# A change to a kernel

A Trainium2 kernel in Tile. Each change is traced through the code before it is run; then its result is given, and at the end why.

## The inputs

From the reference program:

~~~python
D_MODEL = 1024
BATCH = 1
SEQ = 1024
DEPTH = 1
EPS = 1e-6
CHUNK = 64
GLA_HEADS = 4
GLA_DK = 128
GLA_DV = 256
GLA_QK = GLA_HEADS * GLA_DK
GLA_V = GLA_HEADS * GLA_DV
GLA_GATE_RANK = 16
GLA_GATE_TEMP = 16.0
RET_HEADS = 4
RET_DK = 256
RET_DV = 512
RET_QK = RET_HEADS * RET_DK
RET_V = RET_HEADS * RET_DV
ROPE_BASE = 10000.0
IN_SPLITS = (GLA_QK, GLA_QK, GLA_V, GLA_V, GLA_GATE_RANK, RET_QK, RET_QK, RET_V, RET_V, D_MODEL, D_MODEL)
D_IN = sum(IN_SPLITS)
N_GROUPS = 4
EXPERTS_PER_GROUP = 8
N_EXPERTS = N_GROUPS * EXPERTS_PER_GROUP
TOP_K_IN_GROUP = 2
EXPERT_HIDDEN = 512
EXPERT_BLOCK = 128
kernel_name = "hybrid_gla_retnet_hmoe_block"
_drawn_inputs = setup_inputs
def setup_inputs(seed: int = 0) -> dict:
    key = jax.random.key(seed)
    ks = jax.random.split(key, 24)
    f32 = jnp.float32
    def nrm(k, shape, scale):
        return jax.random.normal(k, shape, f32) * scale
    x = jax.random.normal(ks[0], (BATCH, SEQ, D_MODEL), f32)
    offsets = jax.random.randint(ks[1], (BATCH, 1), 0, 512)
    positions = (jnp.arange(SEQ, dtype=jnp.int32)[None, :] + offsets).astype(jnp.int32)
    return {
        "x": x,
        "positions": positions,
        "norm_mix_w": 1.0 + nrm(ks[2], (DEPTH, D_MODEL), 0.02),
        "w_in": nrm(ks[3], (DEPTH, D_MODEL, D_IN), D_MODEL ** -0.5),
        "gla_gk_up": nrm(ks[4], (DEPTH, GLA_GATE_RANK, GLA_QK), GLA_GATE_RANK ** -0.5),
        "gla_gk_bias": nrm(ks[5], (DEPTH, GLA_QK), 0.1),
        "gla_norm_w": 1.0 + nrm(ks[6], (DEPTH, GLA_DV), 0.02),
        "w_branch_gla": nrm(ks[7], (DEPTH, GLA_V, D_MODEL), GLA_V ** -0.5),
        "ret_norm_w": 1.0 + nrm(ks[8], (DEPTH, RET_V), 0.02),
        "w_branch_ret": nrm(ks[9], (DEPTH, RET_V, D_MODEL), RET_V ** -0.5),
        "w_out": nrm(ks[10], (DEPTH, D_MODEL, D_MODEL), D_MODEL ** -0.5),
        "norm_ffn_w": 1.0 + nrm(ks[11], (DEPTH, D_MODEL), 0.02),
        "router_group_w": nrm(ks[12], (DEPTH, D_MODEL, N_GROUPS), D_MODEL ** -0.5),
        "router_group_b": nrm(ks[13], (DEPTH, N_GROUPS), 0.01),
        "router_expert_w": nrm(ks[14], (DEPTH, N_GROUPS, D_MODEL, EXPERTS_PER_GROUP), D_MODEL ** -0.5),
        "router_expert_b": nrm(ks[15], (DEPTH, N_GROUPS, EXPERTS_PER_GROUP), 0.01),
        "expert_w_gate": nrm(ks[16], (DEPTH, N_EXPERTS, D_MODEL, EXPERT_HIDDEN), D_MODEL ** -0.5),
        "expert_w_up": nrm(ks[17], (DEPTH, N_EXPERTS, D_MODEL, EXPERT_HIDDEN), D_MODEL ** -0.5),
        "expert_w_down": nrm(ks[18], (DEPTH, N_EXPERTS, EXPERT_HIDDEN, D_MODEL), EXPERT_HIDDEN ** -0.5),
        "norm_final_w": 1.0 + nrm(ks[19], (D_MODEL,), 0.02),
    }
def setup_inputs(seed=0):
    import zlib
    import numpy as np
    out = dict(_drawn_inputs(seed))
    spreads = {}
    factors = {'gla_norm_w': 11.023,
     'ret_norm_w': 13.012,
     'router_group_b': 20.84,
     'router_expert_b': 15.628,
     'norm_final_w': 8.027,
     'norm_ffn_w': 3.246}
    for name, (base, spread) in spreads.items():
        noise = np.random.default_rng([zlib.crc32(name.encode()), seed]).standard_normal(out[name].shape)
        drawn = base * np.exp(spread * noise) if base else spread * noise
        out[name] = __import__('jax').numpy.asarray(drawn.astype(out[name].dtype))
    for name, factor in factors.items():
        out[name] = (out[name] * factor).astype(out[name].dtype)
    return out
~~~

## The kernel

This version passes the check below. Parts that the changes do not touch are left out, as marked.

~~~python
import numpy as np
import concourse.bass as bass
import concourse.tile as tile
from concourse import mybir
from concourse.bass import ds
import concourse._compat as _compat
def _warn_once_fixed(msg, *args, **kwargs):
    kwargs.pop("level", None)
_compat.warn_once_per_call_stack = _warn_once_fixed
_compat.log.warn_once_per_call_stack = _warn_once_fixed
bass.log.warn_once_per_call_stack = _warn_once_fixed
F32 = mybir.dt.float32
F32R = mybir.dt.float32r
BF16 = mybir.dt.bfloat16
I32 = mybir.dt.int32
AF = mybir.ActivationFunctionType
OP = mybir.AluOpType
AX = mybir.AxisListType
EPS = 1e-6
D = 1024
SEQ = 1024
HALF = 512
NEXP = 32
OFF_GQ, OFF_GK, OFF_GV, OFF_GG, OFF_GD = 0, 512, 1024, 2048, 3072
OFF_RQ, OFF_RK, OFF_RV, OFF_RG = 3088, 4112, 5136, 7184
OFF_MA, OFF_MB = 9232, 10256
GUARD = -60.0
BIG = 3.0e38
NSLOT = 36
NRAW = 5
CAP = 112
_COLS = {}
_W = 0
# ... lines 34 to 37 left out
CONST_W = _W
def _const_table():
    t = np.zeros((128, CONST_W), np.float32)
    def put(name, a):
        o, w = _COLS[name]
        t[:, o:o + w] = np.asarray(a, np.float64).reshape(128, w).astype(np.float32)
# ... lines 44 to 61 left out
TWO_PI = (6.283203125, -1.7818063497543335e-05, 2.430840251310684e-10)
PI = float(np.float32(np.pi))
STEPS = []
def STEP(tc, name):
    STEPS.append((tc.nc.next_id(), name))
def hybrid_block(tc, a, out, dbg=None):
    nc = tc.nc
    ACT, DVE, PE, POOL, SP = nc.scalar, nc.vector, nc.tensor, nc.gpsimd, nc.sync
# ... lines 70 to 88 left out
    consts = top.enter_context(tc.tile_pool(name="consts", bufs=1))
    psum = top.enter_context(tc.tile_pool(name="psum", bufs=8, space=bass.MemoryType.PSUM))
    wraw = top.enter_context(tc.tile_pool(name="wraw", bufs=2))
    wsp = top.enter_context(tc.tile_pool(name="wsp", bufs=2))
    small = top.enter_context(tc.tile_pool(name="small", bufs=2))
    def bank(shape=(128, 512), dt=F32):
        return psum.tile(list(shape), dt, name="bank", tag="bank")
    def rsqrt(dst, src, n, p=128):
        t = small.tile([128, 16], I32, name="rs_i", tag="rs_i")[:p, :n]
        y = small.tile([128, 16], F32, name="rs_y", tag="rs_y")[:p, :n]
        b = small.tile([128, 16], F32, name="rs_b", tag="rs_b")[:p, :n]
        DVE.tensor_scalar(t, src.bitcast(I32), 1, None, op0=OP.logical_shift_right)
        DVE.tensor_scalar(y.bitcast(I32), t, -1, 0x5f3759df, op0=OP.mult, op1=OP.add)
        for i in range(3):
            DVE.tensor_mul(b, y, y)
            DVE.scalar_tensor_tensor(b, b, -0.5, src, op0=OP.mult, op1=OP.mult)
            DVE.scalar_tensor_tensor(dst if i == 2 else y, b, 1.5, y, op0=OP.add, op1=OP.mult)
    def split(hi, lo, src, scale=None):
        if scale is None:
            ACT.copy(hi, src)
            DVE.tensor_sub(lo, src, hi.bitcast(F32))
        else:
            ACT.activation(hi, src, AF.Copy, scale=scale)
            DVE.scalar_tensor_tensor(lo, src, scale, hi.bitcast(F32), op0=OP.mult, op1=OP.subtract)
    class Acc:
        def __init__(self, ps, n):
            self.ps, self.n, self.i = ps, n, 0
        def add(self, lh, ll, rh, rl):
            for l, r in ((lh, rh), (lh, rl), (ll, rh)):
                PE.matmul(self.ps, l, r, start=self.i == 0, stop=self.i == 3 * self.n - 1)
                self.i += 1
    def load_w(src, kt, n, swap=False):
        raw = wraw.tile([128, kt, n], F32, name="w_raw", tag="w_raw")
        SP.dma_start(raw, src)
        if swap:
            hi = wsp.tile([128, kt, 2, n // 2], F32R, name="w_hi", tag="w_hi")
            lo = wsp.tile([128, kt, 2, n // 2], F32R, name="w_lo", tag="w_lo")
# ... lines 126 to 129 left out
        else:
            hi = wsp.tile([128, kt, n], F32R, name="w_hi", tag="w_hi")
            lo = wsp.tile([128, kt, n], F32R, name="w_lo", tag="w_lo")
# ... lines 133 to 136 left out
    ypool = top.enter_context(tc.tile_pool(name="ypool", bufs=8))
    rsm = top.enter_context(tc.tile_pool(name="rsm", bufs=1))
    upool = top.enter_context(tc.tile_pool(name="upool", bufs=4))
    mixers = contextlib.ExitStack()
    trig = mixers.enter_context(tc.tile_pool(name="trig", bufs=1))
    slots = mixers.enter_context(tc.tile_pool(name="slots", bufs=NSLOT))
    def slot(shape=(128, 512), dt=F32):
        return slots.tile(list(shape), dt, name="slot", tag="slot")
# ... lines 145 to 147 left out
    ct = consts.tile([128, CONST_W], F32, name="ct")
    SP.dma_start(ct, a["consts"])
    def C(name):
        o, w = _COLS[name]
        return ct[:, o:o + w]
# ... lines 153 to 158 left out
    def column(eng, name, src, n):
        t = consts.tile([128, n], F32, name=name)
        eng.dma_start(t, src.rearrange("(n p) -> p n", p=128))
        return t
    nmix = column(SP, "nmix", a["norm_mix_w"][0], 8)
    gkb = column(POOL, "gkb", a["gla_gk_bias"][0], 4)
    gku = consts.tile([16, 512], F32, name="gku")
# ... lines 166 to 169 left out
    wr = consts.tile([128, 8, 36], F32, name="wr")
# ... lines 171 to 173 left out
    rb = consts.tile([128, 36], F32, name="rb")
# ... lines 175 to 178 left out
    strict_b = consts.tile([128, 128], BF16, name="strict_b")
    DVE.tensor_copy(strict_b, C("strict"))
    ones_b = consts.tile([128, 128], BF16, name="ones_b")
    DVE.memset(ones_b, 1.0)
    s_gla = consts.tile([128, 4, 256], F32, name="s_gla")
    E_all = consts.tile([128, 2, 8, 32], F32, name="E_all")
    rk_all = consts.tile([128, 8, 2], F32, name="rk_all")
    rows_v = consts.tile([128, 8, 2, 2], F32, name="rows_v")
    DVE.tensor_copy(rows_v[:, :, :, 0], desth)
    DVE.tensor_copy(rows_v[:, :, :, 1], destl)
    wts_v = consts.tile([128, 8, 2, 3], BF16, name="wts_v")
    rows_b = consts.tile([128, 8, 2, 2, 32], BF16, name="rows_b")
    wts_b = consts.tile([128, 8, 2, 3, 32], BF16, name="wts_b")
    avs = consts.tile([128, 8, 2, CAP], BF16, name="avs")
    base = consts.tile([128, 32], F32, name="base")
    DVE.memset(base, 0.0)
    flag_i = consts.tile([1, 2], I32, name="flag_i")
# ... lines 196 to 198 left out
    def sq_sum(dst, src, cols):
        j = small.tile([128, 512], BF16, name="junk", tag="junk")[:src.shape[0], :cols]
        ACT.activation(j, src, AF.Square, accum_out=dst)
    def rms_tail(rstd, s2, n, p=128):
        ss = small.tile([128, 16], F32, name="ss")
        DVE.tensor_add(ss[:p, :n], s2[:p, :n, 0], s2[:p, :n, 1])
        DVE.tensor_scalar(ss[:p, :n], ss[:p, :n], 1.0 / D, EPS, op0=OP.mult, op1=OP.add)
        rsqrt(rstd[:p, :n], ss[:p, :n], n, p)
    class Half:
        def __init__(self, half):
            self.half, self.tok0 = half, HALF * half
            self.kept = {}
            self.x = x_t[:, 4 * half:4 * half + 4, :]
        def load_x(self):
            if self.half == 0:
                self.xn = x0
                return
            self.xn = [[slot(), slot()] for t in range(4)]
            for t in range(4):
                for c in range(2):
                    SP.dma_start(self.xn[t][c], self.x[:, t, 512 * c:512 * c + 512])
        def norm_x(self, t):
            s2 = small.tile([128, 4, 2], F32, name="s2")
            rstd = small.tile([128, 16], F32, name="rstd")
            for c in range(2):
                sq_sum(s2[:, 0, c:c + 1], self.xn[t][c], 512)
            rms_tail(rstd, s2, 1)
            for c in range(2):
                DVE.tensor_scalar(self.xn[t][c], self.xn[t][c], rstd[:, 0:1], None, op0=OP.mult)
        def turn_tile(self, ps, k, t):
            PE.transpose(ps[:, 128 * t:128 * t + 128], self.xn[t][k // 4][:, 128 * (k % 4):128 * (k % 4) + 128], ident)
        def turn_out(self, ps, k):
            if k % 4 == 0:
                self.ut = [upool.tile([128, 4, HALF], F32R, name=n, tag="big") for n in ("uh", "ul")]
            hi, lo = (z[:, k % 4, :] for z in self.ut)
            split(hi, lo, ps, nmix[:, k:k + 1])
            self.uh.append(hi)
            self.ul.append(lo)
        def start_x(self):
            self.uh, self.ul = [], []
            banks = [bank() for k in range(8)]
            for t in range(4):
                self.norm_x(t)
                for k in range(8):
                    self.turn_tile(banks[k], k, t)
            for k in range(8):
                self.turn_out(banks[k], k)
        def turn_x(self):
            self.uh, self.ul = [], []
            for k in range(8):
                ps = bank()
                for t in range(4):
                    self.turn_tile(ps, k, t)
                self.turn_out(ps, k)
        def feat(self, w, c0):
            ps = bank()
            acc = Acc(ps, 8)
            for k in range(8):
                acc.add(w[0][:, k, c0:c0 + 128], w[1][:, k, c0:c0 + 128], self.uh[k], self.ul[k])
            return ps
        def toks(self, w, part, accs):
            if part == 0:
                accs[:] = [Acc(bank(), 8) for t in range(4)]
            for t in range(4):
                for k in range(4):
                    s = slice(128 * t, 128 * t + 128)
                    accs[t].add(self.uh[4 * part + k][:, s], self.ul[4 * part + k][:, s], w[0][:, k, :], w[1][:, k, :])
        def gate(self, w, i, c, keep=False):
            for j in range(2):
                ps = self.feat(w, 128 * j)
                s = slot()
                ACT.activation(s, ps, AF.Sigmoid)
                if keep:
                    self.kept[2 * c + j] = s
                else:
                    SP.dma_start(sm_d[i][:, 2 * c + j, :], s)
        def decay_in(self, w):
            ps = self.feat(w, 0)
            self.gd = slot((16, 512))
            ACT.copy(self.gd, ps[0:16, :])
        def decay_a(self):
            self.la, self.es = [], []
            for h in range(4):
                ps = bank()
                PE.matmul(ps, gku[:, 128 * h:128 * h + 128], self.gd, start=True, stop=True)
                l, e = slot(), slot()
                DVE.tensor_scalar(l, ps, gkb[:, h:h + 1], 0.0, op0=OP.add, op1=OP.min)
                ACT.activation(e, ps, AF.Abs, bias=gkb[:, h:h + 1])
                self.la.append(l)
                self.es.append(e)
            for h in range(4):
                ACT.activation(self.es[h], self.es[h], AF.Exp, scale=-1.0)
        def decay_b(self):
            self.mn = small.tile([128, 4], F32, name="mn")
            for h in range(4):
                e, l = self.es[h], self.la[h]
                ACT.activation(e, e, AF.Ln, bias=1.0)
                DVE.tensor_sub(l, l, e)
                SP.dma_start(la_d[:, h, :], l)
                DVE.tensor_tensor_scan(e, C("reset"), l, 0.0, op0=OP.mult, op1=OP.add)
                DVE.tensor_reduce(self.mn[:, h:h + 1], e.rearrange("p (c i) -> p c i", c=4)[:, :, 127], axis=AX.X, op=OP.min)
        def decay_c(self):
            self.ep, self.en = [], []
            self.el = small.tile([128, 4, 4], F32, name="el")
# ... lines 303 to 310 left out
            mn1 = small.tile([128, 1], F32, name="mn1")
            DVE.tensor_reduce(mn1, self.mn, axis=AX.X, op=OP.min)
            self.mn1 = mn1
        def decay_d(self):
            ps = bank()
            PE.transpose(ps[0:1, 0:128], self.mn1, ident)
            mn2 = small.tile([1, 2], F32, name="mn2")
            DVE.tensor_reduce(mn2[:, 0:1], ps[0:1, 0:128], axis=AX.X, op=OP.min)
            DVE.tensor_scalar(mn2[:, 1:2], mn2[:, 0:1], 16.0 * GUARD, None, op0=OP.is_lt)
            DVE.tensor_copy(flag_i[:, self.half:self.half + 1], mn2[:, 1:2])
        def gla_q(self, w, pair):
            self.qt = []
            for j in range(2):
                ps = self.feat(w, 128 * j)
                q = self.ep[2 * pair + j]
                DVE.scalar_tensor_tensor(q, ps, 128.0 ** -0.5, q, op0=OP.mult, op1=OP.mult)
                self.qt.append(q)
        def gla_k(self, w, pair):
            self.kt = []
            for j in range(2):
                ps = self.feat(w, 128 * j)
                k = self.en[2 * pair + j]
                DVE.tensor_mul(k, ps, k)
                self.kt.append(k)
        def gla_v(self, w, part):
            if part == 0:
                self.accs = []
            self.toks(w, part, self.accs)
            if part == 1:
                self.v = []
                for t in range(4):
                    s = slot((128, 2, 256))
                    ACT.copy(s.rearrange("p j d -> p (j d)"), self.accs[t].ps)
                    self.v.append(s)
        def gla_g(self, w, part, pair):
            if part == 0:
                self.accs = []
            self.toks(w, part, self.accs)
            if part == 1:
                self.gg = getattr(self, "gg", {})
                for t in range(4):
                    s = slot((128, 2, 256))
                    ACT.activation(s.rearrange("p j d -> p (j d)"), self.accs[t].ps, AF.Silu)
                    self.gg[pair, t] = s
        def gla_scores(self):
            self.sc, self.kk = [], []
            for j in range(2):
                q, k = self.qt[j], self.kt[j]
                ps = bank((128, 4, 128))
                for c in range(4):
                    PE.matmul(ps[:, c, :], k[:, 128 * c:128 * c + 128], q[:, 128 * c:128 * c + 128], start=True, stop=True)
                sc = slot((128, 4, 128))
                DVE.tensor_mul(sc, ps, mask[:, None, :].broadcast_to([128, 4, 128]))
# ... lines 364 to 370 left out
        def gla_chunk(self, c, pair):
            half = self.half
            first = half == 0 and c == 0
            last = half == 1 and c == 3
            self.og = getattr(self, "og", {})
            po = bank((128, 2, 256))
            so = slot((128, 2, 256))
            self.og[pair, c] = so
            for j in range(2):
                h = 2 * pair + j
                vc = self.v[c][:, j, :]
                PE.matmul(po[:, j, :], self.sc[j][:, c, :], vc, start=True, stop=first)
                if not first:
                    PE.matmul(po[:, j, :], self.qt[j][:, 128 * c:128 * c + 128], s_gla[:, h, :], start=False, stop=True)
                if not last:
                    pu = bank((128, 256))
                    PE.matmul(pu, self.kk[j][:, c, :], vc, start=True, stop=True)
                    el = self.el[:, h, c:c + 1]
                    if first:
                        DVE.tensor_scalar(s_gla[:, h, :], pu, el, None, op0=OP.mult)
                    else:
                        tmp = small.tile([128, 256], F32, name="s_tmp", tag="s_tmp")
                        DVE.tensor_add(tmp, pu, s_gla[:, h, :])
                        DVE.tensor_scalar(s_gla[:, h, :], tmp, el, None, op0=OP.mult)
            ACT.copy(so, po)
        def gla_exact(self):
            half = self.half
            flag = nc.values_load(flag_i[0:1, half:half + 1], min_val=0, max_val=1)
            with tc.If(flag > 0):
                ones = small.tile([128, 1], F32, name="ones_f")
                DVE.memset(ones, 1.0)
                def room(dt=F32):
                    return ypool.tile([128, HALF], dt, name="yb", tag="yb")
                def feats(c0):
                    ps = bank()
                    for k in range(8):
                        w, u = room(), room()
                        SP.dma_start(w[:, :128], w_in[:, k, c0:c0 + 128])
                        DVE.tensor_add(u, self.uh[k].bitcast(F32), self.ul[k].bitcast(F32))
                        PE.matmul(ps, w[:, :128], u, start=k == 0, stop=k == 7)
                    return ps
                for h in range(4):
                    q, k, al = room(), room(), room()
# ... lines 414 to 422 left out
                    with tc.For_i(0, 256, n) as i:
                        s0 = small.tile([128, n], F32, name="s0")
# ... lines 425 to 428 left out
                        s1 = small.tile([128, n], F32, name="s1")
                        ps = bank((128, 4, n))
                        for u in range(n):
                            vb, kv = room(), room()
                            SP.dma_start(vb, vt_d[ds(i + (256 * h + u), 1), :].broadcast_to([128, HALF]))
                            DVE.tensor_mul(kv, k, vb)
                            DVE.tensor_tensor_scan(vb, al, kv, s0[:, u:u + 1], op0=OP.mult, op1=OP.add)
                            DVE.tensor_copy(s1[:, u:u + 1], vb[:, HALF - 1:HALF])
                            DVE.tensor_mul(kv, vb, q)
                            for t in range(4):
                                PE.matmul(ps[:, t, u:u + 1], kv[:, 128 * t:128 * t + 128], ones, start=True, stop=True)
                        ob = small.tile([128, 4, n], F32, name="ob")
                        ACT.copy(ob, ps)
# ... lines 442 to 448 left out
        def gla_norm(self, pair):
            ss = small.tile([128, 16], F32, name="ss")[:, :8]
            rstd = small.tile([128, 16], F32, name="rstd")[:, :8]
            for t in range(4):
                for j in range(2):
                    sq_sum(ss[:, 2 * t + j:2 * t + j + 1], self.og[pair, t][:, j, :], 256)
            DVE.tensor_scalar(ss, ss, 1.0 / 256, EPS, op0=OP.mult, op1=OP.add)
            rsqrt(rstd, ss, 8)
            for t in range(4):
                for j in range(2):
                    o = self.og[pair, t][:, j, :]
                    DVE.scalar_tensor_tensor(o, o, rstd[:, 2 * t + j:2 * t + j + 1], self.gg[pair, t][:, j, :],
                                             op0=OP.mult, op1=OP.mult)
        def gla_turn(self, pair):
            if pair == 0:
                self.gh, self.gl = [], []
            for j in range(2):
                for f in range(2):
                    ps = bank()
                    for t in range(4):
                        PE.transpose(ps[:, 128 * t:128 * t + 128], self.og[pair, t][:, j, 128 * f:128 * f + 128], ident)
                    hi, lo = slot(dt=F32R), slot(dt=F32R)
                    split(hi, lo, ps, gnw[:, f:f + 1])
                    self.gh.append(hi)
                    self.gl.append(lo)
        def gla_y(self, w, c):
            for j in range(2):
                s = slot()
                SP.dma_start(s, sm_d[0][:, 2 * c + j, :])
                ps = bank()
                acc = Acc(ps, 8)
                for k in range(8):
                    acc.add(w[0][:, k, 128 * j:128 * j + 128], w[1][:, k, 128 * j:128 * j + 128], self.gh[k], self.gl[k])
                DVE.tensor_mul(s, s, ps)
                SP.dma_start(ma_d[:, 2 * c + j, :], s)
        def angles(self):
# ... lines 485 to 488 left out
            DVE.tensor_copy(n_, pos_i)
            DVE.tensor_scalar(ang, n_, C("theta"), None, op0=OP.mult)
            MG = 1.5 * 2.0 ** 23
            DVE.tensor_scalar(n_, ang, 1.0 / (2.0 * np.pi), MG, op0=OP.mult, op1=OP.add)
            DVE.tensor_scalar(n_, n_, MG, None, op0=OP.subtract)
            DVE.tensor_scalar(nh, n_, MG * 2048, None, op0=OP.add)
            DVE.tensor_scalar(nh, nh, MG * 2048, None, op0=OP.subtract)
            DVE.tensor_sub(nl, n_, nh)
            for i, c in enumerate(TWO_PI[:2]):
                DVE.scalar_tensor_tensor(r, nh, -c, ang if i == 0 else r, op0=OP.mult, op1=OP.add)
                DVE.scalar_tensor_tensor(r, nl, -c, r, op0=OP.mult, op1=OP.add)
            DVE.scalar_tensor_tensor(r, n_, -TWO_PI[2], r, op0=OP.mult, op1=OP.add)
            self.sin = trig.tile([128, HALF], F32, name="sin_t")
            self.cos = trig.tile([128, HALF], F32, name="cos_t")
            def wrap(z, tmp):
                DVE.tensor_scalar(tmp, z, PI, -2.0 * np.pi, op0=OP.is_gt, op1=OP.mult)
                DVE.tensor_add(z, z, tmp)
            wrap(r, ang)
            DVE.tensor_scalar(ang, r, -PI, 2.0 * np.pi, op0=OP.is_lt, op1=OP.mult)
            DVE.tensor_add(r, r, ang)
            DVE.tensor_scalar(r, r, PI, -PI, op0=OP.min, op1=OP.max)
# ... lines 510 to 514 left out
        def rotary(self, w):
            pe, po = self.feat(w, 0), self.feat(w, 128)
            res = []
            for p0, p1, op in ((pe, po, OP.subtract), (po, pe, OP.add)):
                t0, t1 = slot(), slot()
                DVE.tensor_mul(t0, p0, self.cos)
                DVE.tensor_mul(t1, p1, self.sin)
                DVE.tensor_tensor(t0, t0, t1, op=op)
                hi, lo = slot(dt=F32R), slot(dt=F32R)
                split(hi, lo, t0)
                res.append((t0, hi, lo))
            return res
        def ret_k(self, w):
            self.kr = self.rotary(w)
        def ret_q(self, w):
            self.qr = self.rotary(w)
        def ret_kturn(self):
            self.kh, self.kl = [], []
            for j2 in range(2):
                ps = bank((128, 2, 256))
                for j in range(2):
                    for two in range(2):
                        c0 = 128 * (2 * j2 + j)
                        PE.transpose(ps[:, j, 128 * two:128 * two + 128], self.kr[two][0][:, c0:c0 + 128], ident)
                hi, lo = slot((128, 2, 256), F32R), slot((128, 2, 256), F32R)
                split(hi, lo, ps)
                self.kh += [hi[:, 0], hi[:, 1]]
                self.kl += [lo[:, 0], lo[:, 1]]
        def ret_scores(self):
            self.ph, self.pl = [], []
            for j in range(4):
# ... lines 546 to 548 left out
                acc = Acc(ps[:, :512 - i0], 2)
                s = slice(128 * j, 128 * j + 128)
                for two in range(2):
                    _, khi, klo = self.kr[two]
# ... lines 553 to 556 left out
                dg = small.tile([128, 128], F32, name="diag", tag="diag")
# ... lines 558 to 563 left out
        def ret_v(self, w, part, h):
            if part == 0:
                self.accs = []
            self.toks(w, part, self.accs)
            if part == 1:
                self.vh = [slot(dt=F32R) for _ in range(4)]
                self.vl = [slot(dt=F32R) for _ in range(4)]
                for t in range(4):
                    split(self.vh[t], self.vl[t], self.accs[t].ps, gneg[:, h, t:t + 1])
        def ret_g(self, w, part, h):
            if part == 0:
                self.accs = []
            self.toks(w, part, self.accs)
            if part == 1:
                self.sg = [slot() for _ in range(4)]
                for t in range(4):
                    ACT.activation(self.sg[t], self.accs[t].ps, AF.Silu)
        def ret_state(self, h):
            gam = 1.0 - 2.0 ** (-5.0 - h)
            if self.half == 0:
                for two in range(2):
                    ps = bank()
                    acc = Acc(ps, 4)
                    for j in range(4):
                        s = slice(128 * two, 128 * two + 128)
                        acc.add(self.kh[j][:, s], self.kl[j][:, s], self.vh[j], self.vl[j])
                    st = slot()
# ... lines 591 to 601 left out
        def ret_hand(self):
            o = {k: getattr(self, k) for k in ("qr", "ph", "pl", "vh", "vl", "sg")}
            if self.half:
                o["sh"], o["sl"] = self.sh, self.sl
            self.o = o
        def ret_out(self, h):
            o = self.o
            mv = small.tile([128, 4, 2], F32, name="mv")
            for i in range(4):
                ps = bank()
                acc = Acc(ps, i + 1 + (2 if self.half else 0))
                if self.half:
                    for two in range(2):
                        _, qhi, qlo = o["qr"][two]
                        s = slice(128 * i, 128 * i + 128)
                        acc.add(qhi[:, s], qlo[:, s], o["sh"][two], o["sl"][two])
                for j in range(i + 1):
                    s = slice(128 * (i - j), 128 * (i - j) + 128)
                    acc.add(o["ph"][j][:, s], o["pl"][j][:, s], o["vh"][j], o["vl"][j])
                bs = small.tile([128, 6], F32, name="bs", tag="bs")
                DVE.bn_stats(bs, ps)
                DVE.bn_aggr(mv[:, i, :], bs)
                DVE.scalar_tensor_tensor(o["sg"][i], ps, mv[:, i, 0:1], o["sg"][i], op0=OP.subtract, op1=OP.mult)
            rstd = small.tile([128, 16], F32, name="rstd")
            vv = small.tile([128, 16], F32, name="ss")
# ... lines 627 to 632 left out
        def ret_turn(self, h):
            sg = self.o["sg"]
            self.oh, self.ol = [], []
            for f in range(4):
                ps = bank()
                for t in range(4):
                    PE.transpose(ps[:, 128 * t:128 * t + 128], sg[t][:, 128 * f:128 * f + 128], ident)
                hi, lo = slot(dt=F32R), slot(dt=F32R)
                split(hi, lo, ps, rnw[:, 4 * h + f:4 * h + f + 1])
                self.oh.append(hi)
                self.ol.append(lo)
        def ret_y(self, w, h, c):
            if h == 0 and c == 0:
                self.yb = [ypool.tile([128, HALF], F32, name="yb", tag="yb") for f in range(8)]
            for f in range(4):
                ps = bank()
                acc = Acc(ps, 4)
                for k in range(4):
                    s = slice(128 * f, 128 * f + 128)
                    acc.add(w[0][:, k, s], w[1][:, k, s], self.oh[k], self.ol[k])
                y = self.yb[4 * c + f]
# ... lines 654 to 665 left out
        def load_m(self):
            self.mg, self.mh, self.ml = [], [], []
            for f in range(8):
                m = slot()
                SP.dma_start(m, ma_d[:, f, :])
                g = self.kept.get(f)
                if g is None:
                    g = slot()
                    SP.dma_start(g, sm_d[1][:, f, :])
                self.mg.append((m, g))
        def load_h(self):
            self.ht = [[slot(), slot()] for t in range(4)]
            self.s2 = rsm.tile([128, 4, 2], F32, name="s2r")
            self.nfb = [slot(), slot()]
            src = a["norm_ffn_w"]
            for c in range(2):
                for t in range(4):
                    SP.dma_start(self.ht[t][c], self.x[:, t, 512 * c:512 * c + 512])
                SP.dma_start(self.nfb[c], bass.AP(tensor=src.tensor, offset=src.offset + 512 * c, ap=[[0, 128], [1, 512]]))
        def project(self, w, c, part):
            if part == 0:
                self.accs_h = [Acc(bank(), 8) for t in range(4)]
            for t in range(4):
                s = slice(128 * t, 128 * t + 128)
                for k in range(4):
                    self.accs_h[t].add(self.mh[4 * part + k][:, s], self.ml[4 * part + k][:, s], w[0][:, k, :], w[1][:, k, :])
                if part == 1:
                    h = self.ht[t][c]
                    DVE.tensor_add(h, h, self.accs_h[t].ps)
                    SP.dma_start(h_d[self.tok0 + 128 * t:self.tok0 + 128 * t + 128, 512 * c:512 * c + 512], h)
                    sq_sum(self.s2[:, t, c:c + 1], h, 512)
        def turn_h(self, c):
# ... lines 698 to 711 left out
            if c == 0:
                self.lg = rsm.tile([128, 4, 36], F32, name="lg")
# ... lines 714 to 716 left out
        def route_a(self):
            self.rstd = rstd = rsm.tile([128, 4], F32, name="rstd_r")
            rms_tail(rstd, self.s2, 4)
            for c in range(2):
                for t in range(4):
                    s = self.ht[t][c]
                    ACT.activation(s, s, AF.Copy, scale=rstd[:, t:t + 1])
                    r0 = self.tok0 + 128 * t
                    SP.dma_start(u2_d[r0:r0 + 128, 512 * c:512 * c + 512], s)
        def route_b(self):
# ... lines 727 to 730 left out
            def sm_(n, name):
                return rsm.tile([128, 4, n], F32, name=name)
            def col(t):
                return t[:, :, 0]
            def first_max(src, n, name):
                mx, km = sm_(1, name + "mx"), sm_(1, name + "km")
                e, oh = sm_(n, name + "e"), sm_(n, name + "oh")
                DVE.tensor_reduce(col(mx), src, axis=AX.X, op=OP.max)
                DVE.tensor_tensor(e, src, mx.broadcast_to([128, 4, n]), op=OP.is_equal)
                DVE.tensor_mul(e, e, C("desc")[:, None, 0:n].broadcast_to([128, 4, n]))
                DVE.tensor_reduce(col(km), e, axis=AX.X, op=OP.max)
                DVE.tensor_tensor(oh, e, km.broadcast_to([128, 4, n]), op=OP.is_equal)
                return mx, oh
            def chosen(kk, oh):
                E = E_all[:, kk, 4 * half:4 * half + 4, :]
                DVE.tensor_mul(E.rearrange("p t (g e) -> p t g e", g=4),
                               ohg[:, :, :, None].broadcast_to([128, 4, 4, 8]),
                               oh[:, :, None, :].broadcast_to([128, 4, 4, 8]))
                for i in range(2):
                    POOL.tensor_mul(rows_b[:, 4 * half:4 * half + 4, kk, i, :], E,
                                    rows_v[:, 4 * half:4 * half + 4, kk, i:i + 1].broadcast_to([128, 4, 32]))
                return E
            mg, ohg = first_max(lg[:, :, 0:4], 4, "g")
            tmp = rsm.tile([128, 4, 4, 8], F32, name="etmp")
# ... lines 755 to 759 left out
            E0 = chosen(0, oh1)
            DVE.scalar_tensor_tensor(es, oh1, -BIG, es, op0=OP.mult, op1=OP.add)
            m2, oh2 = first_max(es, 8, "b")
            E1 = chosen(1, oh2)
            self.eb = rsm.tile([128, 4, 32], BF16, name="eb")
            DVE.tensor_add(self.eb, E0, E1)
            self.r = mg, m1, m2
        def route_c(self):
            half = self.half
            ps = bank((128, 5, 32))
            for t in range(4):
                for i in range(t):
                    PE.matmul(ps[:, t, :], ones_b, self.eb[:, i, :], start=i == 0, stop=False)
                PE.matmul(ps[:, t, :], strict_b, self.eb[:, t, :], start=t == 0, stop=True)
            for i in range(4):
                PE.matmul(ps[:, 4, :], ones_b, self.eb[:, i, :], start=i == 0, stop=i == 3)
            rk = rsm.tile([128, 4, 32], F32, name="rk")
            DVE.tensor_add(rk, ps[:, 0:4, :], base[:, None, :].broadcast_to([128, 4, 32]))
            for kk in range(2):
                tm = rsm.tile([128, 4, 32], F32, name="rkt")
# ... lines 780 to 782 left out
        def route_d(self):
            half, lg = self.half, self.lg
            mg, m1, m2 = self.r
            def sm_(n, name):
                return rsm.tile([128, 4, n], F32, name=name)
            ge, gs, gi = sm_(4, "ge"), sm_(1, "gs"), sm_(1, "gi")
            dd, den, wt = sm_(1, "dd"), sm_(1, "den"), sm_(2, "wt")
            DVE.tensor_tensor(ge, lg[:, :, 0:4], mg.broadcast_to([128, 4, 4]), op=OP.subtract)
            ACT.activation(ge, ge, AF.Exp)
# ... lines 792 to 796 left out
            DVE.reciprocal(den, den)
            DVE.tensor_mul(wt[:, :, 0:1], gi, den)
            DVE.tensor_mul(wt[:, :, 1:2], wt[:, :, 0:1], dd)
            pt = wts_v[:, 4 * half:4 * half + 4]
            for i in range(3):
                DVE.tensor_copy(pt[:, :, :, i], wt)
                if i < 2:
                    DVE.tensor_sub(wt, wt, pt[:, :, :, i])
            for kk in range(2):
                for i in range(3):
                    DVE.tensor_mul(wts_b[:, 4 * half:4 * half + 4, kk, i, :], E_all[:, kk, 4 * half:4 * half + 4, :],
                                   pt[:, :, kk, i:i + 1].broadcast_to([128, 4, 32]))
    def list_rows(ps, half):
        for kk in range(2):
            DVE.tensor_tensor(avs[:, 4 * half:4 * half + 4, kk, :], C("iota")[:, None, 0:CAP].broadcast_to([128, 4, CAP]),
                              rk_all[:, 4 * half:4 * half + 4, kk:kk + 1].broadcast_to([128, 4, CAP]), op=OP.is_equal)
        for kk in range(2):
            for t in range(4 * half, 4 * half + 4):
                PE.matmul(ps, avs[:, t, kk, :], rows_b[:, t, kk], start=t == 0 and kk == 0, stop=t == 7 and kk == 1)
    def list_wts(ps, half):
        for kk in range(2):
            for t in range(4 * half, 4 * half + 4):
                PE.matmul(ps, avs[:, t, kk, :], wts_b[:, t, kk], start=t == 0 and kk == 0, stop=t == 7 and kk == 1)
    def rows_out(ps, gix):
        d0 = rsm.tile([CAP, 32], F32, name="d0")
        DVE.tensor_scalar(d0, ps[:, 0, :], 32.0, 4096.0, op0=OP.mult, op1=OP.add)
        DVE.tensor_add(gix, ps[:, 1, :], d0)
    def wts_out(ps, swt):
        d0 = rsm.tile([CAP, 32], F32, name="d0")
        DVE.tensor_copy(d0, ps[:, 2, :])
        DVE.tensor_add(d0, ps[:, 1, :], d0)
        DVE.tensor_add(swt, ps[:, 0, :], d0)
    gix = consts.tile([CAP, 32], I32, name="gix")
    swt = consts.tile([CAP, 32], F32, name="swt")
    class Lists:
        half = 2
        def first(self):
            self.pr, self.pw = bank((CAP, 2, 32)), bank((CAP, 3, 32))
            list_rows(self.pr, 0)
            list_wts(self.pw, 0)
        def rows(self):
            list_rows(self.pr, 1)
            rows_out(self.pr, gix)
        def wts(self):
            list_wts(self.pw, 1)
            wts_out(self.pw, swt)
    lists = Lists()
    H = [Half(0), Half(1)]
    prog = []
    def add(fn, *args, spec=None):
        prog.append((spec, fn, args))
    def s256(off, swap=False):
        return (w_in[:, :, off:off + 256], 8, 256, swap)
    def s512(w, off, part):
        return (w[:, 4 * part:4 * part + 4, off:off + 512], 4, 512, False)
    def seq(z):
        d = {}
        def put(name, fn, *args, spec=None):
            d.setdefault(name, []).append((spec, fn, args))
# ... lines 856 to 883 left out
        for h in range(4):
            put(f"rk{h}", z.ret_k, spec=s256(OFF_RK + 256 * h, True))
            put(f"rq{h}", z.ret_q, spec=s256(OFF_RQ + 256 * h, True))
            for part in range(2):
                put(f"rv{h}{part}", z.ret_v, part, h, spec=s512(w_in, OFF_RV + 512 * h, part))
# ... lines 889 to 899 left out
        for c in range(2):
            for part in range(2):
                put(f"wo{c}{part}", z.project, c, part, spec=s512(w_out, 512 * c, part))
            put(f"th{c}", z.turn_h, c)
        return d
    S = [seq(z) for z in H]
    S.append({n: [(None, getattr(lists, n), ())] for n in ("first", "rows", "wts")})
    def do(half, *names):
        for n in names:
            prog.extend(S[half][n])
    def middle(half, mix):
        def at(n):
            for z, names in mix.get(n, ()):
                do(z, *names)
# ... lines 914 to 978 left out
    mp = moe.enter_context(tc.tile_pool(name="mp", bufs=2))
    mk = moe.enter_context(tc.tile_pool(name="mk", bufs=1))
    mraw = moe.enter_context(tc.tile_pool(name="mraw", bufs=NRAW))
    count = [0]
    def raw_tile(shape):
        i = count[0] % (6 + NRAW)
        count[0] += 1
        if i < 4:
            return upool.tile(shape, F32, name="m_raw", tag="big")
        if i < 6:
            return wraw.tile(shape, F32, name="m_raw", tag="w_raw")
        return mraw.tile(shape, F32, name="m_raw", tag="m_raw")
    def dsplit(raw):
        shape = list(raw.shape)
        hi = wsp.tile(shape, F32R, name="m_hi", tag="w_hi")
        lo = wsp.tile(shape, F32R, name="m_lo", tag="w_lo")
        n = shape[1] // 2
        for s in (slice(0, n), slice(n, 2 * n)):
            split(hi[:, s], lo[:, s], raw[:, s])
        return hi, lo
    class Expert:
        def __init__(self, wg, wu, wd, xg, gi, wt):
            self.wg, self.wu, self.wd, self.xg, self.gi, self.wt = wg, wu, wd, xg, gi, wt
        def rows(self):
            POOL.indirect_dma_start(out=self.xg, out_offset=None, in_=u2_d[:, :],
                                    in_offset=bass.IndirectOffsetOnAxis(ap=self.gi, axis=0),
                                    bounds_check=SEQ - 1, oob_is_err=False)
            self.xh = mp.tile([128, 8, CAP], F32R, name="xh")
            self.xl = mp.tile([128, 8, CAP], F32R, name="xl")
            xs = self.xg.rearrange("t (f k) -> t k f", k=8)
            for g in range(2):
                ps = bank((128, 4, CAP))
                for k in range(4):
                    PE.transpose(ps[:, k, :], xs[:, 4 * g + k, :], ident[0:CAP, 0:CAP])
                split(self.xh[:, 4 * g:4 * g + 4], self.xl[:, 4 * g:4 * g + 4], ps)
        def gate_up(self):
            self.accs = [Acc(bank((CAP, 512)), 8), Acc(bank((CAP, 512)), 8)]
            for g in range(2):
                for w, acc in zip((self.wg, self.wu), self.accs):
                    raw = raw_tile([128, 4, 512])
                    SP.dma_start(raw, w.rearrange("(p k) n -> p k n", k=8)[:, 4 * g:4 * g + 4, :])
                    hi, lo = dsplit(raw)
                    for k in range(4):
                        acc.add(self.xh[:, 4 * g + k, :], self.xl[:, 4 * g + k, :], hi[:, k, :], lo[:, k, :])
            self.hid = ypool.tile([CAP, 512], F32, name="hid", tag="yb")
            ACT.activation(self.hid, self.accs[0].ps, AF.Silu)
            DVE.tensor_mul(self.hid, self.hid, self.accs[1].ps)
        def turn(self):
            ps = bank((128, 4, CAP))
            hs = self.hid.rearrange("t (f k) -> t k f", k=4)
            for k in range(4):
                PE.transpose(ps[:, k, :], hs[:, k, :], ident[0:CAP, 0:CAP])
            self.hh = ypool.tile([128, 4, CAP], F32R, name="hh", tag="yb")
            self.hl = ypool.tile([128, 4, CAP], F32R, name="hl", tag="yb")
            split(self.hh, self.hl, ps)
        def down(self, last=False):
            accs = [Acc(bank((CAP, 512)), 4), Acc(bank((CAP, 512)), 4)]
            for g in range(2):
                raw = raw_tile([128, 2, 1024])
                SP.dma_start(raw, self.wd.rearrange("(p k) n -> p k n", k=4)[:, 2 * g:2 * g + 2, :])
                hi, lo = dsplit(raw)
                for n in range(2):
                    for k in range(2):
                        s = slice(512 * n, 512 * n + 512)
                        accs[n].add(self.hh[:, 2 * g + k, :], self.hl[:, 2 * g + k, :], hi[:, k, s], lo[:, k, s])
            if last:
                return accs
            ys = mp.tile([CAP, D], F32, name="ys")
            for n in range(2):
                ACT.activation(ys[:, 512 * n:512 * n + 512], accs[n].ps, AF.Copy, scale=self.wt)
            POOL.indirect_dma_start(out=h_d[:, :], out_offset=bass.IndirectOffsetOnAxis(ap=self.gi, axis=0), in_=ys,
                                    in_offset=None, bounds_check=SEQ - 1, oob_is_err=False, compute_op=OP.add)
    count = [0]
    STEP(tc, "lists")
    xgs = []
    for i in range(3):
        t = mk.tile([CAP, D], F32, name=f"xg{i}")
        POOL.memset(t, 0.0)
        xgs.append(t)
    ex = [Expert(a["expert_w_gate"][0, e], a["expert_w_up"][0, e], a["expert_w_down"][0, e], xgs[e % 3],
                 gix[:, e:e + 1], swt[:, e:e + 1]) for e in range(NEXP)]
    def overflow():
        cf = mp.tile([1, 32], F32, name="cf")
        ci = mk.tile([1, 32], I32, name="ci")
        nb_f = mp.tile([1, 1], F32, name="nb_f")
        nb_i = mk.tile([1, 1], I32, name="nb_i")
        DVE.tensor_reduce(nb_f, base[0:1, :], axis=AX.X, op=OP.max)
        DVE.tensor_scalar(cf, C("iota")[0:1, 1:33], float(CAP), nb_f, op0=OP.mult, op1=OP.is_lt)
        DVE.tensor_reduce(nb_f, cf, axis=AX.X, op=OP.add)
        DVE.tensor_copy(nb_i, nb_f)
        nb = nc.values_load(nb_i[0:1, 0:1], min_val=0, max_val=(SEQ - 1) // CAP)
        with tc.If(nb > 0):
            gix2 = mp.tile([CAP, 32], I32, name="gix2")
            swt2 = mp.tile([CAP, 32], F32, name="swt2")
            with tc.For_i(0, nb, 1):
                DVE.tensor_scalar(rk_all, rk_all, -float(CAP), None, op0=OP.add)
                DVE.tensor_scalar(base, base, -float(CAP), None, op0=OP.add)
                DVE.tensor_scalar(cf, base[0:1, :], 0.0, None, op0=OP.max)
                DVE.tensor_copy(ci, cf)
                pr, pw = bank((CAP, 2, 32)), bank((CAP, 3, 32))
                for half in range(2):
                    list_rows(pr, half)
                    list_wts(pw, half)
                rows_out(pr, gix2)
                wts_out(pw, swt2)
                SP.dma_start(ix_d, gix2)
                SP.dma_start(iw_d, swt2)
                with tc.For_i(0, NEXP, 1) as e:
                    left = nc.values_load(ci[0:1, ds(e, 1)], min_val=0, max_val=SEQ)
                    with tc.If(left > 0):
                        gi = mp.tile([CAP, 1], I32, name="gi")
                        wi = mp.tile([CAP, 1], F32, name="wi")
                        SP.dma_start(gi, ix_d[:, ds(e, 1)])
                        SP.dma_start(wi, iw_d[:, ds(e, 1)])
                        x = Expert(a["expert_w_gate"][0, ds(e, 1)].rearrange("o k n -> (o k) n"),
                                   a["expert_w_up"][0, ds(e, 1)].rearrange("o k n -> (o k) n"),
                                   a["expert_w_down"][0, ds(e, 1)].rearrange("o k n -> (o k) n"), xgs[0], gi, wi)
                        x.rows()
                        x.gate_up()
                        x.turn()
                        x.down()
    ex[0].rows()
    for e in range(NEXP):
        STEP(tc, f"expert{e}")
        ex[e].gate_up()
        if e + 1 < NEXP:
            ex[e + 1].rows()
        if 0 < e < NEXP - 1:
            ex[e - 1].down()
        ex[e].turn()
        if e == NEXP - 2:
            ex[e].down()
        if e == 3:
            overflow()
    STEP(tc, "final")
    fw = raw_tile([128, D])
    src = a["norm_final_w"]
    SP.dma_start(fw, bass.AP(tensor=src.tensor, offset=src.offset, ap=[[0, 128], [1, D]]))
    def final_norm(zs, p):
        n = len(zs)
        s2 = small.tile([128, 4, 2], F32, name="s2")
        rstd = small.tile([128, 16], F32, name="rstd")
        for i, z in enumerate(zs):
            for c in range(2):
                sq_sum(s2[:p, i, c:c + 1], z[:, 512 * c:512 * c + 512], 512)
        rms_tail(rstd, s2, n, p)
        for i, z in enumerate(zs):
            DVE.scalar_tensor_tensor(z, z, rstd[:p, i:i + 1], fw[:p], op0=OP.mult, op1=OP.mult)
    hr = ex[-2].xg
    POOL.indirect_dma_start(out=hr, out_offset=None, in_=h_d[:, :],
                            in_offset=bass.IndirectOffsetOnAxis(ap=ex[-1].gi, axis=0),
                            bounds_check=SEQ - 1, oob_is_err=False)
    accs = ex[-1].down(last=True)
    zs = []
    for t in range(0, 8, 2):
        zz = raw_tile([128, 2, D])
        for i in range(2):
            SP.dma_start(zz[:, i, :], h_d[128 * (t + i):128 * (t + i) + 128, :])
            zs.append(zz[:, i, :])
    for t in range(0, 8, 2):
        if t == 4:
            for n in range(2):
                s = slice(512 * n, 512 * n + 512)
                DVE.scalar_tensor_tensor(hr[:, s], accs[n].ps, ex[-1].wt, hr[:, s], op0=OP.mult, op1=OP.add)
            final_norm([hr], CAP)
        final_norm(zs[t:t + 2], 128)
        for i in range(2):
            SP.dma_start(out_t[:, t + i, :], zs[t + i])
    POOL.indirect_dma_start(out=out[0], out_offset=bass.IndirectOffsetOnAxis(ap=ex[-1].gi, axis=0), in_=hr,
                            in_offset=None, bounds_check=SEQ - 1, oob_is_err=False)
    moe.close()
    top.close()
_INS = ["x", "positions", "norm_mix_w", "w_in", "gla_gk_up", "gla_gk_bias", "gla_norm_w", "w_branch_gla", "ret_norm_w",
        "w_branch_ret", "w_out", "norm_ffn_w", "router_group_w", "router_group_b", "router_expert_w", "router_expert_b",
        "expert_w_gate", "expert_w_up", "expert_w_down", "norm_final_w"]
def kernel(**inputs):
    import concourse.bacc as bacc
    from concourse.bass_utils import run_bass_kernel_spmd
    nc = bacc.Bacc("TRN2", target_bir_lowering=False, num_devices=1)
    arrays, a = {}, {}
    for name in _INS + ["consts"]:
        v = _const_table() if name == "consts" else np.ascontiguousarray(inputs[name])
        arrays[f"in_{name}_dram"] = v
        a[name] = nc.dram_tensor(f"in_{name}_dram", v.shape, mybir.dt.from_np(v.dtype), kind="ExternalInput").ap()
    out = nc.dram_tensor("out_0_dram", (1, SEQ, D), F32, kind="ExternalOutput").ap()
    with tile.TileContext(nc) as tc:
        hybrid_block(tc, a, out)
    r = run_bass_kernel_spmd(nc, [arrays], core_ids=[0])
    return r.results[0]["out_0_dram"]
~~~

## The check

Each version is built for the chip and then run in the instruction-level simulator with its race detector on. The run must end, and the outputs must be finite and agree with the reference within bounds. A version can fail by a data race, a semaphore race, a deadlock, NaN or inf, wrong values, a read of memory that it has not written, or a refusal by the build. The simulator fills memory that was never written with NaN and refuses most reads of bytes that still belong to an earlier tile. Tile gives a tile its slot at its first write; tiles of one tag take their slots in the order in which the code first writes them, while other ready work may be reordered; a deadlock over slots is found when the kernel is built.

## Change 1, to the kernel above

~~~diff
--- before.py
+++ after.py
@@ -1041,11 +1041,11 @@
                     for k in range(2):
                         s = slice(512 * n, 512 * n + 512)
                         accs[n].add(self.hh[:, 2 * g + k, :], self.hl[:, 2 * g + k, :], hi[:, k, s], lo[:, k, s])
-            if last:
-                return accs
             ys = mp.tile([CAP, D], F32, name="ys")
             for n in range(2):
                 ACT.activation(ys[:, 512 * n:512 * n + 512], accs[n].ps, AF.Copy, scale=self.wt)
+            if last:
+                return ys
             POOL.indirect_dma_start(out=h_d[:, :], out_offset=bass.IndirectOffsetOnAxis(ap=self.gi, axis=0), in_=ys,
                                     in_offset=None, bounds_check=SEQ - 1, oob_is_err=False, compute_op=OP.add)
     count = [0]
@@ -1108,8 +1108,8 @@
         ex[e].turn()
         if e == NEXP - 2:
             ex[e].down()
-        if e == 3:
-            overflow()
+    ys = ex[-1].down(last=True)
+    overflow()
     STEP(tc, "final")
     fw = raw_tile([128, D])
     src = a["norm_final_w"]
@@ -1124,11 +1124,10 @@
         rms_tail(rstd, s2, n, p)
         for i, z in enumerate(zs):
             DVE.scalar_tensor_tensor(z, z, rstd[:p, i:i + 1], fw[:p], op0=OP.mult, op1=OP.mult)
-    hr = ex[-2].xg
+    hr = ex[-3].xg
     POOL.indirect_dma_start(out=hr, out_offset=None, in_=h_d[:, :],
                             in_offset=bass.IndirectOffsetOnAxis(ap=ex[-1].gi, axis=0),
                             bounds_check=SEQ - 1, oob_is_err=False)
-    accs = ex[-1].down(last=True)
     zs = []
     for t in range(0, 8, 2):
         zz = raw_tile([128, 2, D])
@@ -1137,9 +1136,7 @@
             zs.append(zz[:, i, :])
     for t in range(0, 8, 2):
         if t == 4:
-            for n in range(2):
-                s = slice(512 * n, 512 * n + 512)
-                DVE.scalar_tensor_tensor(hr[:, s], accs[n].ps, ex[-1].wt, hr[:, s], op0=OP.mult, op1=OP.add)
+            DVE.tensor_add(hr, hr, ys)
             final_norm([hr], CAP)
         final_norm(zs[t:t + 2], 128)
         for i in range(2):
~~~

### Trace

1. The diff, hunk by hunk.
- Hunk 1, `Expert.down`: with `last=True` the method now allocates `ys` (pool `mp`, bufs=2, tag "ys", [112, 1024] fp32), evacuates both `accs` banks (tag "bank") with ACT, and returns `ys` before the scatter-add.
- Hunk 2: `overflow()` leaves `e == 3` and follows the loop, after `ys = ex[-1].down(last=True)`. It touches tags "ys", "xh", "xl", "bank", "yb", "w_hi", "w_lo", the raw tags, and `xgs[0]`, `rk_all`, `base`, `h_d`.
- Hunk 3: `hr` changes from `ex[-2].xg` to `ex[-3].xg`; the late `down(last=True)` call goes.
- Hunk 4: two `scalar_tensor_tensor` reading PSUM become one `DVE.tensor_add(hr, hr, ys)`.

2. Call order at the end of the loop, new code. e=1: gate_up 1, rows 2, down 0, turn 1. e=15: gate_up 15, rows 16, down 14, turn 15. e=30: gate_up 30, rows 31, down 29, turn 30, then `if e == NEXP - 2: ex[e].down()` gives down 30. e=31: gate_up 31, no rows, `0 < e < NEXP - 1` is false, turn 31. Then down 31 with `last=True`, then overflow. Experts 0 to 30 scatter into `h_d` exactly once; expert 31 goes through `ys`.

3. Which buffer is `hr`? `xgs[e % 3]`: ex[-2] is e=30, 30 % 3 = 0, so the old `hr` was `xgs[0]`. ex[-3] is e=29, 29 % 3 = 2, so the new `hr` is `xgs[2]`. Its last reader is the transposes in `ex[29].rows()`, traced at e=28. The gather into `hr` is a write after that read on one tile, which Tile orders. The overflow body uses `xgs[0]` only, so `hr` is apart from it.

4. Are rows of `hr` that the gather skips written? Indices above `bounds_check=SEQ - 1` are skipped. `POOL.memset(t, 0.0)` covers all three `xgs`, and later gathers write finite `u2_d` rows. Every row of `xgs[2]` therefore holds data under its own name. Unused rows are dropped again by the same bounds check at the final scatter into `out[0]`.

5. Who writes `ys` before the new read? Two `ACT.activation(ys[:, 512 * n:512 * n + 512], accs[n].ps, AF.Copy, scale=self.wt)` cover columns 0 to 511 and 512 to 1023 on all 112 partitions. The value is `ps * wt`; the old code formed `accs[n].ps * wt + hr`, the new forms `hr + ys`. The two agree up to rounding. For an unused row the list matmuls give weight 0, and the product of finite `ps` with 0 is finite.

6. Is `DVE.tensor_add(hr, hr, ys)` legal? Both inputs are SBUF fp32 [112, 1024] starting at partition 0. The Trainium skill, "VectorE: DVE Perf Modes", ties the refusal and the hang to two SBUF inputs with different start partitions or quadrants; these start alike. The output coincides exactly with the first input. Its DVE neighbours are the `final_norm(zs[2:4])` tail before it and `rms_tail` after it, linked through tracked tiles.

7. Slots of tag "ys", two in number. The tile of expert 31 is written before `overflow()` and read only at `t == 4` in the final loop, so it holds one slot across the whole conditional. The tile of expert 30 is released when its scatter-add ends, and that scatter is traced before the block. Inside the block `x.down()` allocates one `ys` per traced body, writes it, scatters it, and releases it in the same trip. Demand: 1 held + 1 inside = 2 = bufs. Could the inner tile need the held slot? Slots come from the free pool at first write, and the slot of expert 30 is the free one. The name `ys` inside `down` is local, so the outer variable still names expert 31's tile.

8. Other tags live across the block. In the old position (after turn 3) `hh`, `hl` of expert 3 and `xh`, `xl` of expert 4 were held. In the new position down 31 has consumed `hh`, `hl`, no later `rows()` is pending, and both `accs` banks are released by the ACT copies. Inside the block `pr`, `pw` take 2 banks until `rows_out` and `wts_out`; rows takes 2, gate_up 2, turn 1, down 2; even summed without release that is 9 allocations of which `pr`, `pw` are finished before the inner loop, leaving 7 of 8. "xh" and "xl" need 1 of 2 each. "yb" needs 3 of 8.

9. Raw tiles, `i = count[0] % 11`. Each expert takes 4 + 2 = 6. New order: 32 × 6 = 192 before overflow, which takes counts 192 to 197, i = 5 (wraw), 6 to 10 (mraw). `fw` is count 198, i = 0 (upool, "big", 4 slots). The four `zz` are counts 199 to 202, i = 1, 2, 3 ("big") and 4 ("w_raw"). In the old code `fw` had count 196, i = 9, and the `zz` also had 199 to 202. Does `fw` in "big" starve a `zz`? `fw` plus three `zz` is 4 live tiles on 4 slots. The previous "big" tiles are counts 187 to 190, all consumed by `dsplit` before the block. `fw` is 4 KiB a partition against slots of 8 KiB ([128, 4, 512] at 4 bytes), so no slot grows. No further "big" tile follows, so nothing waits on `fw`.

10. State that overflow changes. It lowers `rk_all` and `base` and rewrites `avs`; it writes `gix2`, `swt2`, not `gix`, `swt`. Of these tensors the code after the block reads `ex[-1].gi` (a column of `gix`) only. The lines that close `mixers` and open `moe` are left out; the diff leaves them untouched.

11. Order on `h_d`. Scatter 30, then the overflow scatter-adds, then the gather into `hr` and the `zz` loads. The Trainium skill, "DMA: Bandwidth & Descriptors", warns that an accumulating DMA beside another access of the same bytes loses writes unless the earlier semaphore is awaited, and that one queue does not order them. All these DMAs name `h_d` in their access patterns, and Tile derives the waits from those; the `If` block is scheduled as one unit between the `h_d` accesses before and after it. The gather is traced after `overflow()`, so tokens of expert 31 whose second expert overflowed have that addition in `hr`. An overflow token of expert 31 itself is not in `gix[:, 31]` and reaches the output through `h_d` and `zz`. No token is counted twice or lost.

12. Waits that go with the removed lines. The old DVE reads of the two banks, `ex[-1].wt` and `hr` vanish; the bank and `swt` reads pass to ACT, and the wait on the gather passes to `tensor_add`, which reads `hr`. `final_norm([hr], CAP)` then reads what `tensor_add` wrote. The final scatter still follows the `out_t` stores in trace order.

13. Weighing. No fault was followed to a failure. The riskiest new access is the read of `ys` at `DVE.tensor_add(hr, hr, ys)` after a conditional loop that allocates the same tag; `mp = ... tile_pool(name="mp", bufs=2)` closes it with one slot held and one free. The exact fit of "big" (4 of 4) is the second tight place. Should slot handling in nested loops need more than one free slot, a build deadlock would result; the printed lines show no such need. The forecast is a pass.

Verdict before the run: it passes the check (chance of passing: 77 in 100).

### Result

The version passed the check.

## Why change 1 passed

A near version deadlocked:

~~~text
DeadlockException: Deadlock detected!
Tile bank_19488 (needed by I-19469, BassTileConditionalBlock from kernel.py::1070) is waiting for a slot of tag 'bank' (without tag= or offset=, a tile's tag is its name) of pool 'psum' (bufs=8); only 2 of that tag's slots are held (by bank_19405, bank_19406), but this control-flow block can't start until as many are free as its body uses.
If the tiles on a line above must be live at the same time, raise bufs= for their tag or give some of them another tag.
  line 1163, in kernel: with tile.TileContext(nc) as tc:
~~~

From that version to this one:

~~~diff
--- before.py
+++ after.py
@@ -1042,9 +1042,9 @@
                         s = slice(512 * n, 512 * n + 512)
                         accs[n].add(self.hh[:, 2 * g + k, :], self.hl[:, 2 * g + k, :], hi[:, k, s], lo[:, k, s])
-            if last:
-                return accs
             ys = mp.tile([CAP, D], F32, name="ys")
             for n in range(2):
                 ACT.activation(ys[:, 512 * n:512 * n + 512], accs[n].ps, AF.Copy, scale=self.wt)
+            if last:
+                return ys
             POOL.indirect_dma_start(out=h_d[:, :], out_offset=bass.IndirectOffsetOnAxis(ap=self.gi, axis=0), in_=ys,
                                     in_offset=None, bounds_check=SEQ - 1, oob_is_err=False, compute_op=OP.add)
@@ -1109,5 +1109,5 @@
         if e == NEXP - 2:
             ex[e].down()
-    accs = ex[-1].down(last=True)
+    ys = ex[-1].down(last=True)
     overflow()
     STEP(tc, "final")
@@ -1125,5 +1125,5 @@
         for i, z in enumerate(zs):
             DVE.scalar_tensor_tensor(z, z, rstd[:p, i:i + 1], fw[:p], op0=OP.mult, op1=OP.mult)
-    hr = ex[-2].xg
+    hr = ex[-3].xg
     POOL.indirect_dma_start(out=hr, out_offset=None, in_=h_d[:, :],
                             in_offset=bass.IndirectOffsetOnAxis(ap=ex[-1].gi, axis=0),
@@ -1137,7 +1137,5 @@
     for t in range(0, 8, 2):
         if t == 4:
-            for n in range(2):
-                s = slice(512 * n, 512 * n + 512)
-                DVE.scalar_tensor_tensor(hr[:, s], accs[n].ps, ex[-1].wt, hr[:, s], op0=OP.mult, op1=OP.add)
+            DVE.tensor_add(hr, hr, ys)
             final_norm([hr], CAP)
         final_norm(zs[t:t + 2], 128)
~~~

The tightest place is the entry to `overflow()`, which now comes after the last expert's `down`. The message gives what decided here: as it puts it, "this control-flow block can't start until as many are free as its body uses".

In the near version `down(last=True)` returned `accs`. Those two banks were read only by the `scalar_tensor_tensor` at `t == 4`, traced after the block. They are likely `bank_19405` and `bank_19406`. That left 6 of 8 banks free. The body allocates 9 bank tiles: 2 for `pr` and `pw`, then 2, 2, 1 and 2 per expert. The message does not print how many it needs at once, but the need must exceed 6. The block waited on banks whose readers waited on the block.

Here `if last: return ys` sits below the two `ACT.activation(ys[...], accs[n].ps, AF.Copy, scale=self.wt)` copies. Both banks are released before the block, and all 8 are free. The tile carried across is `ys`. It holds one of the two slots that tag `ys` has in `mp` (`bufs=2`), and the body's single `ys` takes the other.

The original kernel also returned `accs`, but it made that call long after `overflow()` at `e == 3`. No run shown says whether the overflow branch executed.

On a chip. No chip run of this version is shown, and a pass in the simulator leaves that open.

The trace in hindsight. Step 8 decided it: both `accs` banks are released by the ACT copies before the block. Its "7 of 8" was a liveness estimate rather than the block-entry rule, and the message shows only that the need exceeds 6. Step 13 ranked `ys` as riskiest, but the near run points to the banks.

The build settles both doubts of step 13: one free `ys` slot suffices, and "big" fits at 4 of 4. The counts of step 9 (192, 196, 198, 199 to 202) recompute.

Steps 11 and 12 assumed Tile orders indirect DMAs on `h_d` and `out`, and the definitions of `h_d` and `out_t` are left out.

To carry over. When a `tc.If` or `tc.For_i` block is moved, list per tag the tiles written before it and read after it, and check that the remaining slots cover what the body uses, or, where the body uses more tiles than `bufs` (as here with 9 bank tiles on 8), that all slots are free. Copying PSUM results to SBUF before the block frees the banks, but the SBUF tag then needs the same count.
